# A change to a kernel

A Trainium2 kernel in raw Bass. Each change is traced through the code before it is run; then its result is given, and at the end why.

## The inputs

From the reference program:

~~~python
D_MODEL = 1024
BATCH = 1
SEQ = 2048
DEPTH = 2
CHUNK = 64
HEAD_DIM = 64
RMS_EPS = 1e-6
ATTN_SCALE = HEAD_DIM ** -0.5
A_HEADS = 4
A_V_DIM = 2 * HEAD_DIM
A_QK = A_HEADS * 2 * HEAD_DIM
A_WIDTH = A_HEADS * A_V_DIM
A_Q_BLOCK = 128
B_HEADS = 8
B_KV_HEADS = 2
B_GROUP = B_HEADS // B_KV_HEADS
B_WIDTH = B_HEADS * HEAD_DIM
B_KV = B_KV_HEADS * HEAD_DIM
WINDOW = 128
WINDOW_CHUNKS = WINDOW // CHUNK
T5_BUCKETS = 32
T5_MAX_DIST = 128
C_HEADS = 16
C_WIDTH = C_HEADS * HEAD_DIM
C_LEFT_CHUNKS = 8
C_BAND = (C_LEFT_CHUNKS + 1) * CHUNK
C_REL_CLIP = 128
EVEN_SIZES = (A_QK, A_QK, A_WIDTH, A_WIDTH, B_WIDTH, B_KV, B_KV, B_WIDTH)
EVEN_IN = 2 * A_QK + 2 * A_WIDTH + 2 * B_WIDTH + 2 * B_KV
EVEN_OUT = A_WIDTH + B_WIDTH
ODD_IN = 4 * C_WIDTH
N_EVEN = (DEPTH + 1) // 2
N_ODD = DEPTH // 2
kernel_name = 'chunk_causal_hybrid_diffattn_swa_chunkattn'
_drawn_inputs = setup_inputs
def setup_inputs(seed: int = 0) -> dict:
    key = jax.random.key(seed)
    ks = jax.random.split(key, 12)
    def nrm(k, shape, scale):
        return jax.random.normal(k, shape, jnp.float32) * scale
    return {
        'x': nrm(ks[0], (BATCH, SEQ, D_MODEL), 1.0),
        'norm_g': 1.0 + nrm(ks[1], (DEPTH, D_MODEL), 0.02),
        'final_g': 1.0 + nrm(ks[2], (D_MODEL,), 0.02),
        't5_table': nrm(ks[3], (T5_BUCKETS, A_HEADS + B_HEADS), 0.2),
        'w_in_even': nrm(ks[4], (N_EVEN, D_MODEL, EVEN_IN), D_MODEL ** -0.5),
        'w_out_even': nrm(ks[5], (N_EVEN, EVEN_OUT, D_MODEL), EVEN_OUT ** -0.5),
        'lam_params': nrm(ks[6], (N_EVEN, 4, HEAD_DIM), 0.1),
        'subln_g': 1.0 + nrm(ks[7], (N_EVEN, A_V_DIM), 0.02),
        'sinks': nrm(ks[8], (N_EVEN, B_HEADS), 0.5),
        'w_in_odd': nrm(ks[9], (N_ODD, D_MODEL, ODD_IN), D_MODEL ** -0.5),
        'w_out_odd': nrm(ks[10], (N_ODD, C_WIDTH, D_MODEL), C_WIDTH ** -0.5),
        'c_rel_bias': nrm(ks[11], (N_ODD, C_HEADS, 2 * C_REL_CLIP + 1), 0.2),
    }
def setup_inputs(seed=0):
    import zlib
    import numpy as np
    out = dict(_drawn_inputs(seed))
    spreads = {}
    factors = {'norm_g': 4.019, 'final_g': 7.758, 'subln_g': 8.0, 'sinks': 64.0, 'c_rel_bias': 7.612}
    for name, (base, spread) in spreads.items():
        noise = np.random.default_rng([zlib.crc32(name.encode()), seed]).standard_normal(out[name].shape)
        drawn = base * np.exp(spread * noise) if base else spread * noise
        out[name] = jnp.asarray(drawn.astype(out[name].dtype))
    for name, factor in factors.items():
        out[name] = (out[name] * factor).astype(out[name].dtype)
    return out
~~~

## The kernel

This version passes the check below. Parts that the changes do not touch are left out, as marked.

~~~python
from contextlib import ExitStack
import concourse.bass as bass
from concourse import mybir
F32 = mybir.dt.float32
F32R = mybir.dt.float32r
ALU = mybir.AluOpType
ACT = mybir.ActivationFunctionType
AX = mybir.AxisListType
P = 128
SEQ, D = 2048, 1024
KC = D // P
TILES = SEQ // P
BLK = 512
NBLK = SEQ // BLK
TPB = BLK // P
HD = 64
EPS = 1e-6
SCALE = HD ** -0.5
A_HEADS, B_HEADS, B_GROUP, C_HEADS = 4, 8, 4, 16
BUCKETS, MAX_DIST = 32, 128
CLIP = 128
LAM_INIT = 0.2
MASKED = 1.0e30
# ... lines 24 to 29 stand in the diff
    half = BUCKETS // 2
# ... lines 31 to 51 left out
class Stage:
    def __init__(self, nc, ctx, name, before=None):
        self.nc, self.ctx, self.name, self.before = nc, ctx, name, before
        self.semaphores = []
    def clear_before(self, eng):
        for sem in self.before.semaphores if self.before else []:
            eng.sem_clear(sem)
    def sb(self, name, shape, dt=F32):
        return self.ctx.enter_context(self.nc.sbuf_tensor(f"{self.name}_{name}", shape, dt))
    def ps(self, name, shape):
        return self.ctx.enter_context(self.nc.psum_tensor(f"{self.name}_{name}", shape, F32))
    def sem(self, name):
        self.semaphores.append(self.ctx.enter_context(self.nc.semaphore(f"{self.name}_{name}")))
# ... lines 65 to 71 stand in the diff
        h_lo = st.sb("h_lo", [P, KC, SEQ], F32R)
        w_raw = st.sb("w_raw", [P, KC * WMAX])
        w_hi = st.sb("w_hi", [P, 2, KC * WMAX], F32R)
        w_lo = st.sb("w_lo", [P, 2, KC * WMAX], F32R)
        hi_out = st.sb("hi_out", [P, 2, BLK], F32R)
        lo_out = st.sb("lo_out", [P, 2, BLK], F32R)
        f_out = st.sb("f_out", [P, 2, BLK])
# ... lines 79 to 82 left out
        turned = [st.ps(f"turned{i}", [P, KC, P]) for i in range(2)]
# ... lines 84 to 87 left out
        norm = g_dram is not None
# ... lines 89 to 92 left out
        stored_a, stored_b = st.sems("stored_a", 2), st.sems("stored_b", 2)
        held_pool = st.sem("held_pool")
        if norm:
# ... lines 96 to 101 left out
            at += 2 * BUCKETS
# ... lines 103 to 110 stand in the diff
        for factor, turns, col, col_step, row, row_step, n in qk:
            groups.append((turns, [(("qk", factor), [(col + j * SLAB, col_step, min(SLAB, n * P - j * SLAB))],
                                    (row + j * SLAB, row_step)) for j in range((n + 1) // 2)]))
        for turns, col, col_step, row, row_step, n in gates:
# ... lines 115 to 175 left out
        def _(pool):
            st.clear_before(pool)
            def constants():
                nc.gpsimd.memset(keep["ident"][:, :], 0.0).then_inc(ident_set, 1)
# ... lines 180 to 189 stand in the diff
                    pool.wait_ge(w_lo_done, s + ds_ * turn)
# ... lines 191 to 209 left out
        def _(sp):
            def load_tables():
# ... lines 212 to 217 left out
                sp.dma_start(lam_sb, src["lam_params"].partition_broadcast(P)[:, 0]).then_inc(tables_loaded, 16)
                sp.dma_start(keep["sink"][:, :], src["sinks"].partition_broadcast(P)[:, 0]).then_inc(tables_loaded, 16)
            def store_rows():
# ... lines 221 to 228 stand in the diff
                    b, c = divmod(k, chunks)
                    rows = bass.ds(row + c * P + row_step * turn, P)
                    sp.wait_ge(act_done, v + 1 + du_ * turn)
                    sp.dma_start(qh[rows, b * BLK:(b + 1) * BLK], hi_out[:, buf, :].bitcast(F32)).then_inc(stored_a[buf], 16)
                    sp.wait_ge(dve_done, v + 1 + du_ * turn)
                    sp.dma_start(ql[rows, b * BLK:(b + 1) * BLK], lo_out[:, buf, :].bitcast(F32)).then_inc(stored_b[buf], 16)
                elif kind == "gate":
                    b, c = divmod(k, 2)
                    rows = bass.ds(row + c * P + row_step * turn, P)
                    sp.wait_ge(dve_done, v + 1 + du_ * turn)
                    for part, sem in enumerate((stored_a[buf], stored_b[buf])):
# ... lines 240 to 250 stand in the diff
                sp.dma_start(x_buf[t % 3], x_v[t]).then_inc(x_loaded[t % 3], 16)
                if norm and t == 0:
                    sp.dma_start(g_sb[:, :], g_dram.partition_broadcast(P)).then_inc(g_loaded, 16)
# ... lines 254 to 259 left out
            def body(slab, s, ds_, u, du_, turn, before):
                if s > 0:
                    for k in range(units_of(slab)):
# ... lines 263 to 273 stand in the diff
            n = KC * sum(p[2] for p in first[1])
# ... lines 275 to 331 left out
                chained(nc.vector.tensor_scalar(keep["sink"][:, :], keep["sink"][:, :], -1.0, None, ALU.mult))
                nc.vector.tensor_scalar(keep["sub_g"][:, :], sub_g, 1.0 - LAM_INIT, None, ALU.mult)
                dve.wait_ge(exps_set, 1)
                chained(nc.vector.tensor_tensor(keep["nlam"][:, :], edots[:, 1:2], edots[:, 0:1], ALU.subtract))
                chained(nc.vector.tensor_scalar(keep["nlam"][:, :], keep["nlam"][:, :], -LAM_INIT, None, ALU.add))
# ... lines 337 to 370 left out
        def _(pe):
# ... lines 372 to 379 left out
                    last = nc.tensor.transpose(turned[t % 2][:, c, :], x_buf[t % 3][:, c * P:(c + 1) * P], keep["ident"][:, :])
                last.then_inc(turned_done, 1)
            def body(slab, s, ds_, u, du_, turn, before):
                kind, parts, _ = slab
                n = sum(p[2] for p in parts)
                half = s % 2
                for k in range(units_of(slab)):
# ... lines 387 to 393 stand in the diff
                        pe.wait_ge(h_lo_done, (k // 2 + 1) * TPB)
# ... lines 395 to 399 left out
                    for c in range(KC):
                        if s == 0 and c % (KC // 2) == 1 and TPB + 2 * k < TILES:
                            transposes(TPB + 2 * k + c // (KC // 2))
                        for wt, ht in ((w_hi, h_hi), (w_hi, h_lo), (w_lo, h_hi)):
# ... lines 404 to 407 left out
                            else:
                                b, cc = divmod(k, n // P)
                                last = nc.tensor.matmul(acc[v % 4][:, :], wt[:, half, c * n + cc * P:c * n + (cc + 1) * P],
                                                        ht[:, c, b * BLK:(b + 1) * BLK], **flags)
# ... lines 412 to 420 stand in the diff
        k_sb = [[st.sb(f"k{b}{m}", [P, SEQ], F32R) for m in range(2)] for b in range(2)]
        q_sb = [[[st.sb(f"q{b}{m}{s}", [P, SEQ], F32R) for s in range(2)] for m in range(2)] for b in range(2)]
        v_sb = st.sb("v", [P, 2, TILES, P])
# ... lines 424 to 430 stand in the diff
        part_max = st.sb("part_max", [P, 2, 4])
# ... lines 432 to 437 left out
        logits = [st.ps(f"logits{i}", [P, BLK]) for i in range(RING)]
# ... lines 439 to 445 stand in the diff
            st.sem(x) for x in ("mean_done", "root_done", "norm_done", "norm_turned", "norm_out", "stored"))
        LOADS = 13
        steps = [(h, i) for h in range(A_HEADS) for i in range(TILES)]
        parts = {}
        part = 0
# ... lines 451 to 460 left out
        group = 0
        for g, (h, i) in enumerate(steps):
            turns[g] = []
            for at in range(0, i + 1, TPB):
                turns[g].append((group, at, min(TPB, i + 1 - at)))
# ... lines 466 to 474 stand in the diff
                    sp.wait_ge(pv_done, TILES * (h - 1))
# ... lines 476 to 490 stand in the diff
            sp.wait_ge(stored, 16 * A_HEADS)
        @block.gpsimd
# ... lines 493 to 500 stand in the diff
            def qk(g, m, k):
# ... lines 502 to 522 left out
                    last = nc.tensor.transpose(turned[n % 2][:, t * P:(t + 1) * P], prob[g % 2][0][:, (at + t) * P:(at + t + 1) * P], keep["ident"][:, :])
                last.then_inc(turned_done, 1)
            def pv(g, k):
# ... lines 526 to 532 left out
                for t in range(at, at + tiles):
# ... lines 534 to 543 stand in the diff
                for k in range(NBLK if g >= 2 else 0):
# ... lines 545 to 554 left out
                    last = nc.tensor.transpose(turned[n % 2][:, t * P:(t + 1) * P], out[:, n * TPB + t, :], keep["ident"][:, :])
                last.then_inc(norm_turned, 1)
        @block.vector
        def _(dve):
# ... lines 559 to 582 left out
            def difference(g):
# ... lines 584 to 588 left out
                link(nc.vector.scalar_tensor_tensor(out=ratio[:, :], in0=row_sum[:, 0:1], scalar=keep["nlam"][:, 0:1],
                                                    in1=inv_sum[:, g % 4, 1:2], op0=ALU.mult, op1=ALU.mult))
                for n, at, tiles in turns[g]:
                    cols = slice(at * P, (at + tiles) * P)
                    nc.vector.scalar_tensor_tensor(out=prob[g % 2][0][:, cols], in0=prob[g % 2][1][:, cols], scalar=ratio[:, 0:1],
                                                   in1=prob[g % 2][0][:, cols], op0=ALU.mult, op1=ALU.add).then_inc(diff_done, 1)
# ... lines 595 to 603 stand in the diff
                    maxima(g, 0)
# ... lines 605 to 618 left out
        def _(act):
# ... lines 620 to 636 left out
            def squares(g):
                act.wait_ge(out_done, g + 1)
# ... lines 639 to 644 stand in the diff
                if 1 <= g <= G:
# ... lines 646 to 652 left out
            for n in range(A_HEADS * NBLK):
                h, b = divmod(n, NBLK)
                act.wait_ge(norm_turned, n + 1)
# ... lines 656 to 662 stand in the diff
        q_sb = [st.sb(f"q{b}", [P, SEQ], F32R) for b in range(2)]
        v_sb = st.sb("v", [P, 2, TILES, HD])
# ... lines 665 to 673 stand in the diff
        o_out = st.sb("o_out", [P, 2, BLK])
# ... lines 675 to 677 left out
        turned = st.ps("turned", [P, 2, BLK])
        turned_far = st.ps("turned_far", [P, BLK])
        o_ps = st.ps("o", [P, BLK])
# ... lines 681 to 688 stand in the diff
        stored = st.sems("stored", 2)
        W_PART = D // (heads // 2)
# ... lines 691 to 709 stand in the diff
        def main_leaves(eng, copy, s):
            eng.wait_ge(pair_turned, s + 1)
# ... lines 712 to 716 left out
            else:
                for half in range(2):
# ... lines 719 to 758 stand in the diff
        def _(pool):
            st.clear_before(pool)
            masks = [0]
            def mask(ins):
# ... lines 763 to 782 stand in the diff
                    pool.wait_ge(w_lo_done, n)
                pool.dma_start(w_raw[:, :, :], w_v[:, :, cols]).then_inc(w_loaded, 16)
                pool.wait_ge(w_loaded, 16 + 16 * n)
                nc.gpsimd.tensor_copy(w_hi[:, :, cols], w_raw[:, :, :]).then_inc(w_hi_done, 1)
# ... lines 787 to 802 stand in the diff
                cuts = [(END - w * P, BLK, i - w + 1)] if w > 2 else []
# ... lines 804 to 809 left out
                last.then_inc(qk_done, 1)
# ... lines 811 to 818 stand in the diff
                    for t in range(full(j)):
                        last = nc.tensor.transpose(turned[:, half, t * P:(t + 1) * P], prob[:, j % 4, t * P:(t + 1) * P], keep["ident"][:, :])
                    if long(j):
                        last = nc.tensor.transpose(turned_far[:, half * P:(half + 1) * P], prob[:, j % 4, MAIN * P:WIDE], keep["ident"][:, :])
# ... lines 823 to 834 stand in the diff
                        if t < w:
                            last = nc.tensor.matmul(o_ps[half * HD:(half + 1) * HD, at:at + P],
# ... lines 837 to 848 stand in the diff
                if s < PAIRS:
# ... lines 850 to 853 left out
                if s >= 2:
# ... lines 855 to 871 stand in the diff
                dve.wait_ge(qk_done, k + 1)
# ... lines 873 to 878 left out
                nc.vector.tensor_tensor_reduce(out=to, in0=s, in1=bias[:, b, WIDE - w * P:WIDE + SPARE], scale=1.0, scalar=HIGHEST,
                                               op0=ALU.add, op1=ALU.min, accum_out=neg_max[:, j:j + 1]).then_inc(max_done, 1)
            def far_leaves(s):
# ... lines 882 to 891 stand in the diff
                    maximum(2 * s + 1)
# ... lines 893 to 899 stand in the diff
# ... lines 900 to 908 left out
            def output_leaves(n):
                act.wait_ge(pv_done, (n + 1) * GROUP)
# ... lines 911 to 916 stand in the diff
# ... lines 917 to 924 left out
        st = Stage(nc, ctx, name, before)
# ... lines 926 to 946 left out
        ot = scr["ot"].rearrange("(c p) t -> p c t", p=P)
        gt = scr["gt"].rearrange("(c p) t -> p c t", p=P)
# ... lines 949 to 1059 left out
                    last = nc.tensor.transpose(spread[:, c, :], wide[:, t % 2, 2 * c:2 * c + 2, :], keep["ident"][:, :])
# ... lines 1061 to 1078 left out
A_W = A_HEADS * 2 * HD
BK_COL = 5 * A_W
B_KV = B_HEADS // B_GROUP * HD
BV_COL = BK_COL + B_KV
BG_COL = BV_COL + B_KV
C_W = C_HEADS * HD
# ... lines 1085 to 1095 stand in the diff
            return [mid.enter_context(nc.sbuf_tensor(f"{name}_{part}", [P, KC, D], F32R)) for part in ("hi", "lo")]
        stage = project(nc, None, "p0", keep, x, norm_g[0], src["w_in_even"][0], w_loaded[0],
# ... lines 1098 to 1122 stand in the diff
         "subln_g", "sinks", "w_in_odd", "w_out_odd", "c_rel_bias")
# ... lines 1124 to 1129 left out
    src = {name: nc.dram_tensor(f"in_{name}", arrays[f"in_{name}"].shape, F32, kind="ExternalInput").ap() for name in NAMES}
# ... lines 1131 to 1134 left out
~~~

## The check

Each version is built for the chip and then run in the instruction-level simulator with its race detector on. The run must end, and the outputs must be finite and agree with the reference within bounds. A version can fail by a data race, a semaphore race, a deadlock, NaN or inf, wrong values, a read of memory that it has not written, or a refusal by the build. The simulator fills memory that was never written with NaN and refuses most reads of bytes that still belong to an earlier tile.

## Change 1, to the kernel above

~~~diff
--- before.py
+++ after.py
@@ -24,6 +24,7 @@
 HIGHEST = 3.0e38
 NEAR = 2 * P
 REL = 383
+ROW = 384
 SLAB = 256
 WMAX = 320
 def t5_runs():
@@ -65,7 +66,7 @@
         return self.semaphores[-1]
     def sems(self, name, n):
         return [self.sem(f"{name}{i}") for i in range(n)]
-def project(nc, before, name, keep, x_dram, g_dram, w_dram, w_loaded, qk, gates, v_cols, qh, ql, gt, v_dram, src=None, scr=None):
+def project(nc, before, name, keep, x_dram, g_dram, w_dram, w_loaded, qk, gates, v_cols, scr, src=None):
     with ExitStack() as ctx:
         st = Stage(nc, ctx, name, before)
         h_hi = st.sb("h_hi", [P, KC, SEQ], F32R)
@@ -103,8 +104,10 @@
             tab_c = tables[0:C_HEADS, at:at + 2 * CLIP + 1]
             at += 2 * CLIP + 8
             row_a, row_b, row_c = (tables[0:n, at + r * (REL + 1):at + r * (REL + 1) + REL] for r, n in enumerate((A_HEADS, B_HEADS, C_HEADS)))
-            tables_loaded, rows_stored = st.sem("tables_loaded"), st.sem("rows_stored")
+            tables_loaded, rows_stored, rows_spread = st.sem("tables_loaded"), st.sem("rows_stored"), st.sem("rows_spread")
             ident_set, rows_set, chain, dots_set, exps_set = (st.sem(x) for x in ("ident_set", "rows_set", "chain", "dots_set", "exps_set"))
+        qh, ql, gt = scr["qh"], scr["ql"], scr["gt"]
+        by_head = {name: scr[name].rearrange("h p t d -> t p h d") for name in ("v0_b", "v1")}
         w_v = w_dram.rearrange("(c p) n -> p c n", p=P)
         x_v = x_dram.rearrange("(t p) d -> t p d", p=P)
         groups = []
@@ -180,10 +183,6 @@
                 pool.wait_ge(ident_set, 1)
                 nc.gpsimd.affine_select(out=keep["ident"][:, :], in_=keep["ident"][:, :], compare_op=ALU.not_equal,
                                         fill=1.0, base=0, pattern=[[-1, P]], channel_multiplier=1).then_inc(ident_set, 1)
-                nc.gpsimd.memset(keep["flip"][:, :], 0.0).then_inc(ident_set, 1)
-                pool.wait_ge(ident_set, 3)
-                nc.gpsimd.affine_select(out=keep["flip"][:, :], in_=keep["flip"][:, :], compare_op=ALU.not_equal,
-                                        fill=1.0, base=1 - P, pattern=[[1, P]], channel_multiplier=1).then_inc(ident_set, 1)
             def body(slab, s, ds_, u, du_, turn, before):
                 n = sum(p[2] for p in slab[1])
                 if s >= 1:
@@ -221,8 +220,16 @@
                 sp.wait_ge(rows_set, 3)
                 for r, row in enumerate((row_a, row_b, row_c)):
                     sp.dma_start(scr[("row_a", "row_b", "row_c")[r]], row).then_inc(rows_stored, 16)
+            def spread_row(r):
+                sp.wait_ge(rows_stored, 48)
+                one = scr[("row_a", "row_b", "row_c")[r]][0:1, 0:1]
+                heads = (A_HEADS, B_HEADS, C_HEADS)[r]
+                rows = bass.AP(tensor=one.tensor, offset=one.offset, ap=[[REL, heads], [0, P], [1, REL]])
+                sp.dma_start(scr[("skew_a", "skew_b", "skew_c")[r]][:, :, 0:REL], rows).then_inc(rows_spread, 16)
             def store(slab, v, du_, k, turn):
-                kind, parts, (row, row_step) = slab
+                kind, parts, out = slab
+                if kind != "v":
+                    row, row_step = out
                 buf = v % 2
                 if kind[0] == "qk":
                     chunks = parts[0][2] // P
@@ -240,11 +247,15 @@
                         at = part * BLK // 2
                         sp.dma_start(gt[rows, b * BLK + at:b * BLK + at + BLK // 2], f_out[:, buf, at:at + BLK // 2]).then_inc(sem, 16)
                 else:
-                    n = sum(p[2] for p in parts) // 2
+                    at = 0
                     sp.wait_ge(dve_done, v + 1 + du_ * turn)
-                    for part, sem in enumerate((stored_a[buf], stored_b[buf])):
-                        sp.dma_start(v_dram[k * P:(k + 1) * P, bass.ds(row + part * n + row_step * turn, n)],
-                                     f_out[:, buf, part * n:(part + 1) * n]).then_inc(sem, 16)
+                    for (dest, first, step, n), sem in zip(out, (stored_a[buf], stored_b[buf])):
+                        if n % HD == 0 and dest in by_head:
+                            heads = bass.ds(first // HD + step // HD * turn, n // HD)
+                            sp.dma_start(by_head[dest][k][:, heads, :], f_out[:, buf, at:at + n].rearrange("p (h d) -> p h d", d=HD)).then_inc(sem, 16)
+                        else:
+                            sp.dma_start(scr[dest][k * P:(k + 1) * P, bass.ds(first + step * turn, n)], f_out[:, buf, at:at + n]).then_inc(sem, 16)
+                        at += n
             for t in range(TILES):
                 if t >= 3:
                     sp.wait_ge(turned_done, t - 2)
@@ -263,11 +274,13 @@
                         store(slab, u + k, du_, k, turn)
                 if norm and s == 1:
                     store_rows()
+                if norm and 2 <= s <= 4:
+                    spread_row(s - 2)
             each_slab(sp, body)
             for sem in stored_a + stored_b:
                 sp.wait_ge(sem, 16 * (total_units // 2))
             if norm:
-                sp.wait_ge(rows_stored, 48)
+                sp.wait_ge(rows_spread, 48)
         @block.scalar
         def _(act):
             first = groups[0][1][0]
@@ -387,7 +400,7 @@
                     v = u + k
                     if v == 0 and s == 0:
                         if norm:
-                            pe.wait_ge(ident_set, 4)
+                            pe.wait_ge(ident_set, 2)
                         for t in range(TPB):
                             transposes(t)
                     if s == 0 and k % 2 == 0:
@@ -412,9 +425,9 @@
                     last.then_inc(mm_done, 1)
             each_slab(pe, body)
         return st
-def toeplitz(row_dram, heads):
-    one = row_dram[0:1, 0:1]
-    return bass.AP(tensor=one.tensor, offset=one.offset, ap=[[1, P], [REL, heads], [1, NEAR]])
+def skewed(rows, first, heads):
+    one = rows[first:first + 1, 0:1, P - 1:P]
+    return bass.AP(tensor=one.tensor, offset=one.offset, ap=[[ROW - 1, P], [P * ROW, heads], [1, NEAR]])
 def diff_attn(nc, before, keep, scr):
     with ExitStack() as ctx:
         st = Stage(nc, ctx, "a", before)
@@ -424,7 +437,6 @@
         bias = st.sb("bias", [P, A_HEADS, BLK])
         prob = [[st.sb(f"prob{b}{m}", [P, SEQ]) for m in range(2)] for b in range(2)]
         prob_t = st.sb("prob_t", [P, 2, SEQ])
-        bias_raw = prob[1][1][:, 0:A_HEADS * NEAR].rearrange("p (h j) -> p h j", h=A_HEADS)
         out = st.sb("out", [P, A_HEADS * TILES, P])
         square = st.sb("square", [P, P])
         ssq, mean, root, inv = (st.sb(x, [P, A_HEADS * TILES]) for x in ("ssq", "mean", "root", "inv"))
@@ -439,7 +451,7 @@
         turned = [st.ps(f"turned{i}", [P, BLK]) for i in range(2)]
         o_ps = st.ps("o", [P, P])
         head_loaded = [st.sems(f"head_loaded{b}_", NBLK) for b in range(2)]
-        bias_loaded, flipped, bias_made, mask_set, chain = (st.sem(x) for x in ("bias_loaded", "flipped", "bias_made", "mask_set", "chain"))
+        bias_loaded, mask_set, chain = (st.sem(x) for x in ("bias_loaded", "mask_set", "chain"))
         qk_done, max_done, exp_done, diff_done, turned_done, prob_t_done, pv_done, out_done, sq_done = (
             st.sem(x) for x in ("qk_done", "max_done", "exp_done", "diff_done", "turned_done", "prob_t_done", "pv_done", "out_done", "sq_done"))
         mean_done, root_done, norm_done, norm_turned, norm_out, stored = (
@@ -466,9 +478,17 @@
                 group += 1
         G = len(steps)
         block = ctx.enter_context(nc.Block())
+        def load_map(eng, h, m, n):
+            cols = slice(n * BLK, (n + 1) * BLK)
+            b, loaded = h % 2, head_loaded[h % 2][n]
+            q_at = (2 * h + m) * HD
+            k_at = A_W + q_at
+            for part_, at, other in ((scr["qh"], 0, HD), (scr["ql"], HD, 0)):
+                eng.dma_start(k_sb[b][m][at:at + HD, cols].bitcast(F32), part_[k_at:k_at + HD, cols]).then_inc(loaded, 16)
+                eng.dma_start(q_sb[b][m][0][at:at + HD, cols].bitcast(F32), part_[q_at:q_at + HD, cols]).then_inc(loaded, 16)
+                eng.dma_start(q_sb[b][m][1][other:other + HD, cols].bitcast(F32), part_[q_at:q_at + HD, cols]).then_inc(loaded, 16)
         @block.sync
         def _(sp):
-            sp.dma_start(bias_raw, toeplitz(scr["row_a"], A_HEADS)).then_inc(bias_loaded, 16)
             for h in range(A_HEADS):
                 b = h % 2
                 if h >= 2:
@@ -476,15 +496,12 @@
                 for n in range(NBLK):
                     cols = slice(n * BLK, (n + 1) * BLK)
                     loaded = head_loaded[b][n]
-                    for m in range(2):
-                        q_at = (2 * h + m) * HD
-                        k_at = A_W + q_at
-                        for part_, at, other in ((scr["qh"], 0, HD), (scr["ql"], HD, 0)):
-                            sp.dma_start(k_sb[b][m][at:at + HD, cols].bitcast(F32), part_[k_at:k_at + HD, cols]).then_inc(loaded, 16)
-                            sp.dma_start(q_sb[b][m][0][at:at + HD, cols].bitcast(F32), part_[q_at:q_at + HD, cols]).then_inc(loaded, 16)
-                            sp.dma_start(q_sb[b][m][1][other:other + HD, cols].bitcast(F32), part_[q_at:q_at + HD, cols]).then_inc(loaded, 16)
+                    load_map(sp, h, 0, n)
+                    if h == 0 and n == 0:
+                        continue
+                    load_map(sp, h, 1, n)
                     sp.dma_start(v_sb[:, b, n * TPB:(n + 1) * TPB, :],
-                                 scr["v0"][cols, h * P:(h + 1) * P].rearrange("(t p) c -> p t c", p=P)).then_inc(loaded, 16)
+                                 scr["v0_a"][cols, h * P:(h + 1) * P].rearrange("(t p) c -> p t c", p=P)).then_inc(loaded, 16)
             for h in range(A_HEADS):
                 sp.wait_ge(norm_out, NBLK * (h + 1))
                 sp.dma_start(scr["ot"][h * P:(h + 1) * P, :], prob[h // 2][h % 2][:, :]).then_inc(stored, 16)
@@ -493,8 +510,7 @@
         def _(pool):
             st.clear_before(pool)
             nc.gpsimd.memset(bias[:, :, 0:BLK - NEAR], 0.0).then_inc(mask_set, 1)
-            pool.wait_ge(mask_set, 1)
-            pool.wait_ge(bias_made, A_HEADS // 2)
+            pool.wait_ge(bias_loaded, 16)
             nc.gpsimd.memset(bias[0:HD, :, BLK - HD:BLK], MASKED).then_inc(mask_set, 1)
         @block.tensor
         def _(pe):
@@ -534,10 +550,6 @@
                     last = nc.tensor.matmul(o_ps[:, :], prob_t[:, g % 2, t * P:(t + 1) * P], v_sb[:, h % 2, t, :], start=t == 0, stop=t == i)
                 if k == len(turns[g]) - 1:
                     last.then_inc(pv_done, 1)
-            pe.wait_ge(bias_loaded, 16)
-            for n in range(A_HEADS // 2):
-                nc.tensor.matmul(turned[n % 2][:, :], keep["flip"][:, :], bias_raw[:, 2 * n:2 * n + 2, :], start=True, stop=True).then_inc(flipped, 1)
-            pe.wait_ge(bias_made, A_HEADS // 2)
             for g in range(G + 2):
                 for k in range(NBLK if g < G else 0):
                     qk(g, 0, k)
@@ -595,9 +607,6 @@
             def output(g):
                 dve.wait_ge(pv_done, g + 1)
                 nc.vector.tensor_scalar(out[:, g, :], o_ps[:, :], inv_sum[:, g % 4, 0:1], None, ALU.mult).then_inc(out_done, 1)
-            for n in range(A_HEADS // 2):
-                dve.wait_ge(flipped, n + 1)
-                nc.vector.tensor_copy(bias[:, 2 * n:2 * n + 2, BLK - NEAR:BLK], turned[n % 2][:, :].rearrange("p (h j) -> p h j", h=2)).then_inc(bias_made, 1)
             dve.wait_ge(mask_set, 2)
             for g in range(G + 2):
                 if g < G:
@@ -639,6 +648,9 @@
                 if g >= 1:
                     act.wait_ge(sq_done, g)
                 nc.scalar.activation(square[:, :], out[:, g, :], ACT.Square, accum_out=ssq[:, g:g + 1]).then_inc(sq_done, 1)
+            act.dma_start(bias[:, :, BLK - NEAR:BLK], skewed(scr["skew_a"], 0, A_HEADS)).then_inc(bias_loaded, 16)
+            load_map(act, 0, 1, 0)
+            act.dma_start(v_sb[:, 0, 0:TPB, :], scr["v0_a"][0:BLK, 0:P].rearrange("(t p) c -> p t c", p=P)).then_inc(head_loaded[0][0], 16)
             for g in range(G + 3):
                 if g < G:
                     exponentials(g, 0)
@@ -656,7 +668,7 @@
                 nc.scalar.activation(prob[h // 2][h % 2][:, b * BLK:(b + 1) * BLK], turned[n % 2][:, :], ACT.Copy,
                                      scale=keep["sub_g"][:, 0:1]).then_inc(norm_out, 1)
         return st
-def band_attn(nc, before, name, keep, scr, heads, back, q_row, k_row, group, v_dram, bias_row, o_row, sinks, w_dram, w_loaded, w_hi, w_lo, sums):
+def band_attn(nc, before, name, keep, scr, heads, back, q_row, k_row, group, v_dram, skew, o_row, sinks, w_dram, w_loaded, w_hi, w_lo, sums):
     with ExitStack() as ctx:
         st = Stage(nc, ctx, name, before)
         k_sb = [[st.sb(f"k{b}{s}", [P, SEQ], F32R) for s in range(2)] for b in range(2)]
@@ -665,9 +677,8 @@
         WIDE = (back + 1) * P
         SPARE = 1 if sinks else 0
         MAIN = 4
-        bias_all = st.sb("bias_all", [P, heads, NEAR + SPARE])
-        bias_raw = st.sb("bias_raw", [P, heads, NEAR])
-        bias = st.sb("bias", [P, 2, WIDE + SPARE])
+        BIASES = heads if sinks else 2
+        bias = st.sb("bias", [P, BIASES, WIDE + SPARE])
         shifted = st.sb("shifted", [P, 2, WIDE + SPARE]) if sinks else None
         prob = st.sb("prob", [P, 4, WIDE + SPARE])
         prob_t = st.sb("prob_t", [P, 4, WIDE])
@@ -681,8 +692,11 @@
         HALVES = 2
         HALF = SEQ // HALVES
         head_loaded = [st.sems(f"head_loaded{b}_", HALVES) for b in range(2)]
-        bias_loaded, flipped, bias_made, bias_masked, bias_set = (
-            st.sem(x) for x in ("bias_loaded", "flipped", "bias_made", "bias_masked", "bias_set"))
+        FIRST = ((0, NEAR), (NEAR, 3 * NEAR), (3 * NEAR, SEQ))
+        first_loaded = st.sems("first_loaded", len(FIRST))
+        v_loaded = [st.sems(f"v_loaded{b}_", HALVES) for b in range(2)]
+        bias_loaded = st.sems("bias_loaded", 2)
+        bias_masked, bias_set = (st.sem(x) for x in ("bias_masked", "bias_set"))
         qk_done, max_done, exp_done, zero_set, pv_done, o_done = (
             st.sem(x) for x in ("qk_done", "max_done", "exp_done", "zero_set", "pv_done", "o_done"))
         pair_turned, main_copied, far_copied = (st.sem(x) for x in ("pair_turned", "main_copied", "far_copied"))
@@ -691,19 +705,21 @@
         w_raw = st.sb("w_raw", [P, KC, W_PART])
         w_hi_done, w_lo_done = (st.sem(x) for x in ("w_hi_done", "w_lo_done"))
         w_v = w_dram.rearrange("(c p) n -> p c n", p=P)
-        LOADS = 7
-        MASKS = 4 if sinks else 3
+        LOADS = 6
         G = heads * TILES
         PAIRS = G // 2
         GROUP = 4
         def tile_of(k):
-            return k % TILES // 2 + k % 2 * (TILES // 2)
+            return k % TILES
+        def loads(h):
+            return h // group // 2 + 1 if group == 1 else h // group + 1
         def width(k):
             return min(tile_of(k), back) + 1
         def long(k):
             return width(k) > MAIN
         def full(k):
             return min(width(k), MAIN)
+        fars = [sum(long(2 * e) for e in range(s)) for s in range(PAIRS + 1)]
         mains = [0]
         for s in range(PAIRS):
             mains.append(mains[-1] + (1 if full(2 * s) == full(2 * s + 1) else 2))
@@ -719,40 +735,54 @@
                     n = full(j + half) * P
                     copy(prob_t[:, j % 4 + half, 0:n], turned[:, half, 0:n]).then_inc(main_copied, 1)
         block = ctx.enter_context(nc.Block())
+        def first_piece(eng, n, name):
+            lo, hi = FIRST[n]
+            at, other = (0, HD) if name == "qh" else (HD, 0)
+            keys, cols = scr[name][k_row:k_row + HD, lo:hi], slice(lo, hi)
+            eng.dma_start(q_sb[0][at:at + HD, cols].bitcast(F32), scr[name][q_row:q_row + HD, cols]).then_inc(first_loaded[n], 16)
+            eng.dma_start(k_sb[0][0][at:at + HD, cols].bitcast(F32), keys).then_inc(first_loaded[n], 16)
+            eng.dma_start(k_sb[0][1][other:other + HD, cols].bitcast(F32), keys).then_inc(first_loaded[n], 16)
+            if name == "ql":
+                tiles = slice(lo // P, hi // P)
+                eng.dma_start(v_sb[:, 0, tiles, :], v_dram[0][:, tiles, :]).then_inc(first_loaded[n], 16)
+        def load_qk(eng, h, n):
+            b, cols, loaded = h % 2, slice(n * HALF, (n + 1) * HALF), head_loaded[h % 2][n]
+            q_at, k_at = q_row + h * HD, k_row + h // group * HD
+            for part, at, other in ((scr["qh"], 0, HD), (scr["ql"], HD, 0)):
+                eng.dma_start(q_sb[b][at:at + HD, cols].bitcast(F32), part[q_at:q_at + HD, cols]).then_inc(loaded, 16)
+                if h % group < 2:
+                    eng.dma_start(k_sb[b][0][at:at + HD, cols].bitcast(F32), part[k_at:k_at + HD, cols]).then_inc(loaded, 16)
+                    eng.dma_start(k_sb[b][1][other:other + HD, cols].bitcast(F32), part[k_at:k_at + HD, cols]).then_inc(loaded, 16)
+            if h % group >= 2:
+                eng.sem_inc(loaded, 16 * (LOADS - 2))
+        def load_v(eng, h, n):
+            tiles = slice(n * HALF // P, (n + 1) * HALF // P)
+            eng.dma_start(v_sb[:, h % 2, tiles, :], v_dram[h // group][:, tiles, :]).then_inc(v_loaded[h % 2][n], 16)
         @block.sync
         def _(sp):
-            sp.dma_start(bias_raw[:, :, :], toeplitz(scr[bias_row], heads)).then_inc(bias_loaded, 16)
-            def load(h):
-                b = h % 2
-                q_at, k_at, v_at = q_row + h * HD, k_row + h // group * HD, h // group * HD
-                for n in range(HALVES):
-                    cols = slice(n * HALF, (n + 1) * HALF)
-                    loaded = head_loaded[b][n]
-                    keys = h % group < 2
-                    for part, at, other in ((scr["qh"], 0, HD), (scr["ql"], HD, 0)):
-                        sp.dma_start(q_sb[b][at:at + HD, cols].bitcast(F32), part[q_at:q_at + HD, cols]).then_inc(loaded, 16)
-                        if keys:
-                            sp.dma_start(k_sb[b][0][at:at + HD, cols].bitcast(F32), part[k_at:k_at + HD, cols]).then_inc(loaded, 16)
-                            sp.dma_start(k_sb[b][1][other:other + HD, cols].bitcast(F32), part[k_at:k_at + HD, cols]).then_inc(loaded, 16)
-                    if keys:
-                        sp.dma_start(v_sb[:, b, n * HALF // P:(n + 1) * HALF // P, :],
-                                     v_dram[cols, v_at:v_at + HD].rearrange("(t p) c -> p t c", p=P)).then_inc(loaded, 16)
-                    else:
-                        sp.sem_inc(loaded, 16 * 5)
-            def store(h):
+            for n, (lo, hi) in enumerate(FIRST):
+                first_piece(sp, n, "qh")
+            for n in range(HALVES):
+                load_qk(sp, 1, n)
+                load_v(sp, 1, n)
+            def store(h, r):
                 rows = slice(o_row + h * HD, o_row + (h + 1) * HD)
-                for r in range(2):
-                    n = 2 * h + r
-                    sp.wait_ge(o_done, n + 1)
-                    for half in range(2):
-                        at = half * HALF + r * BLK
-                        sp.dma_start(scr["ot"][rows, at:at + BLK], o_out[half * HD:(half + 1) * HD, n % 2, :]).then_inc(stored[n % 2], 16)
-            load(0)
-            load(1)
+                n = 2 * h + r
+                sp.wait_ge(o_done, n + 1)
+                to = scr["ot"][rows, r * HALF:(r + 1) * HALF].rearrange("d (u x c) -> x d u c", x=2, c=P)
+                for half in range(2):
+                    sp.dma_start(to[half], o_out[half * HD:(half + 1) * HD, n % 2, :].rearrange("d (u c) -> d u c", c=P)).then_inc(stored[n % 2], 16)
             for h in range(heads):
-                store(h)
+                store(h, 0)
                 if h + 2 < heads:
-                    load(h + 2)
+                    sp.wait_ge(qk_done, TILES * (h + 1))
+                    for n in range(HALVES):
+                        load_qk(sp, h + 2, n)
+                store(h, 1)
+                if h + 2 < heads and (h + 2) % group < 2:
+                    sp.wait_ge(pv_done, TILES // 2 * (h + 1))
+                    for n in range(HALVES):
+                        load_v(sp, h + 2, n)
             for b in range(2):
                 sp.wait_ge(stored[b], 32 * heads)
         @block.gpsimd
@@ -763,20 +793,29 @@
                 masks[0] += 1
                 ins.then_inc(bias_masked, 1)
                 pool.wait_ge(bias_masked, masks[0])
-            if back > 1:
+            def load_bias(h):
+                if h >= 2:
+                    pool.wait_ge(max_done, TILES * (h - 1))
+                pool.dma_start(bias[:, h % 2, WIDE - NEAR:WIDE], skewed(skew, h, 1)[:, 0, :]).then_inc(bias_loaded[h % 2], 16)
+            def finish_bias(h):
+                pool.wait_ge(bias_loaded[h % 2], 16 * (h // 2 + 1))
+                nc.gpsimd.memset(bias[0:HD, h % 2, WIDE - HD:WIDE], MASKED).then_inc(bias_set, 1)
+                pool.wait_ge(bias_set, h + 1)
+            if sinks:
+                pool.dma_start(bias[:, :, 0:NEAR], skewed(skew, 0, heads)).then_inc(bias_loaded[0], 16)
+                mask(nc.gpsimd.tensor_copy(bias[:, :, NEAR], keep["sink"][:, :]))
+                pool.wait_ge(bias_loaded[0], 16)
+                mask(nc.gpsimd.memset(bias[0:HD, :, NEAR - HD:NEAR], MASKED))
+                mask(nc.gpsimd.memset(bias[0:HD, :, 0:HD], MASKED))
+                nc.gpsimd.memset(bias[HD:P, :, 0:P], MASKED).then_inc(bias_set, 1)
+                pool.wait_ge(bias_set, 1)
+            else:
+                load_bias(0)
+                load_bias(1)
                 mask(nc.gpsimd.memset(bias[:, :, 0:WIDE - NEAR], 0.0))
                 mask(nc.gpsimd.memset(bias[HD:P, :, 0:HD], MASKED))
-            pool.wait_ge(bias_made, heads // 2)
-            mask(nc.gpsimd.memset(bias_all[0:HD, :, NEAR - HD:NEAR], MASKED))
-            if back == 1:
-                mask(nc.gpsimd.memset(bias_all[0:HD, :, 0:HD], MASKED))
-                mask(nc.gpsimd.memset(bias_all[HD:P, :, 0:P], MASKED))
-            if sinks:
-                mask(nc.gpsimd.tensor_copy(bias_all[:, :, NEAR], keep["sink"][:, :]))
-            def pick(h):
-                if h >= 2:
-                    pool.wait_ge(max_done, TILES * (h - 1))
-                nc.gpsimd.tensor_copy(bias[:, h % 2, WIDE - NEAR:WIDE + SPARE], bias_all[:, h, :]).then_inc(bias_set, 1)
+                finish_bias(0)
+                finish_bias(1)
             def weights(n):
                 cols = slice(n * W_PART, (n + 1) * W_PART)
                 if n >= 1:
@@ -787,16 +826,23 @@
                 pool.wait_ge(w_hi_done, 1 + n)
                 nc.gpsimd.tensor_tensor(w_lo[:, :, cols], w_raw[:, :, :], w_hi[:, :, cols].bitcast(F32), ALU.subtract).then_inc(w_lo_done, 1)
             for n in range(heads // 2):
-                pick(2 * n)
-                pick(2 * n + 1)
+                if n >= 1 and not sinks:
+                    load_bias(2 * n)
+                    finish_bias(2 * n)
+                    load_bias(2 * n + 1)
+                    finish_bias(2 * n + 1)
                 weights(n)
             pool.wait_ge(w_lo_done, heads // 2)
         @block.tensor
         def _(pe):
             def qk(k):
                 b, i, w = k // TILES % 2, tile_of(k), width(k)
-                if k % TILES < HALVES:
-                    pe.wait_ge(head_loaded[b][k % TILES], 16 * LOADS * (k // TILES // 2 + 1))
+                for n, (lo, hi) in enumerate(FIRST if k < TILES else ()):
+                    if i == lo // P:
+                        pe.wait_ge(first_loaded[n], 16 * (LOADS + 1))
+                if k >= TILES and i % (TILES // HALVES) == 0:
+                    h = k // TILES
+                    pe.wait_ge(head_loaded[b][i // (TILES // HALVES)], 16 * LOADS * (h // 2 + (1 if b else 0)))
                 if k >= 2:
                     pe.wait_ge(max_done if sinks else exp_done, k - 1)
                 s_ps = logits[k % 2]
@@ -811,8 +857,8 @@
             def transposes(s):
                 if s >= 1:
                     pe.wait_ge(main_copied, mains[s])
-                    if back >= MAIN:
-                        pe.wait_ge(far_copied, s)
+                    if fars[s] > fars[s - 1]:
+                        pe.wait_ge(far_copied, fars[s])
                 for half in range(2):
                     j = 2 * s + half
                     pe.wait_ge(exp_done, j + 1)
@@ -823,12 +869,15 @@
                 last.then_inc(pair_turned, 1)
             def pv(s):
                 pe.wait_ge(main_copied, mains[s + 1])
-                if back >= MAIN:
-                    pe.wait_ge(far_copied, s + 1)
+                if fars[s + 1] > fars[s]:
+                    pe.wait_ge(far_copied, fars[s + 1])
                 if s % GROUP == 0 and s >= GROUP:
                     pe.wait_ge(o_done, s // GROUP)
                 at = s % GROUP * P
                 j = 2 * s
+                h, i = divmod(j, TILES)
+                if h >= 1 and h % group < 2 and i % (TILES // HALVES) == 0:
+                    pe.wait_ge(v_loaded[h % 2][i // (TILES // HALVES)], 16 * (loads(h) - (0 if h % 2 else 1)))
                 for t in range(max(width(j), width(j + 1))):
                     for half in range(2):
                         w = width(j + half)
@@ -837,12 +886,6 @@
                                                     v_sb[:, j // TILES % 2, tile_of(j + half) - w + 1 + t, :],
                                                     prob_t[:, (j + half) % 4, t * P:(t + 1) * P], start=t == 0, stop=t == w - 1)
                 last.then_inc(pv_done, 1)
-            pe.wait_ge(bias_loaded, 16)
-            for n in range(heads // 2):
-                if n >= 2:
-                    pe.wait_ge(bias_made, n - 1)
-                nc.tensor.matmul(turned[:, n % 2, :], keep["flip"][:, :], bias_raw[:, 2 * n:2 * n + 2, :], start=True, stop=True).then_inc(flipped, 1)
-            pe.wait_ge(bias_made, heads // 2)
             if sinks:
                 pe.wait_ge(zero_set, len(logits))
             for s in range(PAIRS + 2):
@@ -855,17 +898,13 @@
                     pv(s - 2)
         @block.vector
         def _(dve):
-            for n in range(heads // 2):
-                dve.wait_ge(flipped, n + 1)
-                nc.vector.tensor_copy(bias_all[:, 2 * n:2 * n + 2, 0:NEAR], turned[:, n % 2, :].rearrange("p (h j) -> p h j", h=2)).then_inc(bias_made, 1)
             if sinks:
                 for s_ps in logits:
                     nc.vector.memset(s_ps[:, END:END + 1], 0.0).then_inc(zero_set, 1)
                 dve.wait_ge(zero_set, 2)
-            dve.wait_ge(bias_masked, MASKS)
             def maximum(k):
-                b, i, w, j = k // TILES % 2, k % TILES, width(k), k % 4
-                if i == 0:
+                b, i, w, j = k // TILES % BIASES, k % TILES, width(k), k % 4
+                if i == 0 and (k == 0 or not sinks):
                     dve.wait_ge(bias_set, k // TILES + 1)
                 if k >= 4:
                     dve.wait_ge(exp_done, k - 3)
@@ -882,10 +921,8 @@
                 dve.wait_ge(pair_turned, s + 1)
                 if s >= 2:
                     dve.wait_ge(pv_done, s - 1)
-                at = 0 if long(2 * s) else 1
-                j = 2 * s % 4 + at
-                nc.vector.tensor_copy(prob_t[:, j:2 * s % 4 + 2, MAIN * P:WIDE],
-                                      turned_far[:, at * P:2 * P].rearrange("p (a c) -> p a c", c=P)).then_inc(far_copied, 1)
+                j = 2 * s % 4
+                nc.vector.tensor_copy(prob_t[:, j:j + 2, MAIN * P:WIDE], turned_far[:, 0:2 * P].rearrange("p (a c) -> p a c", c=P)).then_inc(far_copied, 1)
             for s in range(PAIRS + 1):
                 if s < PAIRS:
                     maximum(2 * s)
@@ -893,7 +930,7 @@
                 if s >= 1:
                     if sinks:
                         main_leaves(dve, nc.vector.tensor_copy, s - 1)
-                    else:
+                    elif long(2 * s - 2):
                         far_leaves(s - 1)
         @block.scalar
         def _(act):
@@ -911,6 +948,8 @@
                 if n >= 2:
                     act.wait_ge(stored[n % 2], 32 * (n // 2))
                 nc.scalar.activation(o_out[:, n % 2, :], o_ps[:, :], ACT.Copy).then_inc(o_done, 1)
+            for n in range(len(FIRST)):
+                first_piece(act, n, "ql")
             for s in range(PAIRS + 2):
                 if s < PAIRS:
                     exponential(2 * s)
@@ -1085,11 +1124,12 @@
 def trunk(nc, src, out):
     scr = {name: nc.dram_tensor(f"scr_{name}", shape, dt, kind="Internal").ap() for name, shape, dt in (
         ("qh", (2 * C_W, SEQ), F32), ("ql", (2 * C_W, SEQ), F32), ("gt", (D, SEQ), F32), ("ot", (D, SEQ), F32),
-        ("v0", (SEQ, A_W + B_KV), F32), ("v1", (SEQ, C_W), F32), ("x1", (SEQ, D), F32), ("xn", (SEQ, D), F32),
-        ("row_a", (A_HEADS, REL), F32), ("row_b", (B_HEADS, REL), F32), ("row_c", (C_HEADS, REL), F32))}
+        ("v0_a", (SEQ, A_W), F32), ("v0_b", (B_KV // HD, P, TILES, HD), F32), ("v1", (C_HEADS, P, TILES, HD), F32), ("x1", (SEQ, D), F32), ("xn", (SEQ, D), F32),
+        ("row_a", (A_HEADS, REL), F32), ("row_b", (B_HEADS, REL), F32), ("row_c", (C_HEADS, REL), F32),
+        ("skew_a", (A_HEADS, P, ROW), F32), ("skew_b", (B_HEADS, P, ROW), F32), ("skew_c", (C_HEADS, P, ROW), F32))}
     with ExitStack() as ctx:
         keep = {name: ctx.enter_context(nc.sbuf_tensor(f"keep_{name}", shape, F32)) for name, shape in (
-            ("ident", [P, P]), ("flip", [P, P]), ("sink", [P, B_HEADS]), ("sub_g", [P, 1]), ("nlam", [P, 1]))}
+            ("ident", [P, P]), ("sink", [P, B_HEADS]), ("sub_g", [P, 1]), ("nlam", [P, 1]))}
         w_loaded = [ctx.enter_context(nc.semaphore(f"w_loaded{i}")) for i in range(4)]
         x, norm_g = src["x"][0], src["norm_g"]
         def out_weights(name):
@@ -1098,25 +1138,28 @@
                         qk=[(-SCALE, 1, 0, 0, 0, 0, 4), (1.0, 1, A_W, 0, A_W, 0, 4), (-SCALE, 1, 4 * A_W, 0, 2 * A_W, 0, 4),
                             (1.0, 1, BK_COL, 0, 3 * A_W, 0, 1)],
                         gates=[(2, 3 * A_W, BG_COL - 3 * A_W, 0, A_W, 4)],
-                        v_cols=[(1, [([(2 * A_W, 0, WMAX)], (0, 0)),
-                                     ([(2 * A_W + WMAX, 0, A_W - WMAX), (BV_COL, 0, B_KV)], (WMAX, 0))])],
-                        qh=scr["qh"], ql=scr["ql"], gt=scr["gt"], v_dram=scr["v0"], src=src, scr=scr)
+                        v_cols=[(1, [([(2 * A_W, 0, WMAX)], (("v0_a", 0, 0, WMAX // 2), ("v0_a", WMAX // 2, 0, WMAX // 2))),
+                                     ([(2 * A_W + WMAX, 0, A_W - WMAX), (BV_COL, 0, B_KV)],
+                                      (("v0_a", WMAX, 0, A_W - WMAX), ("v0_b", 0, 0, B_KV)))])],
+                        scr=scr, src=src)
         stage = diff_attn(nc, stage, keep, scr)
         with ExitStack() as mid:
             w_hi, w_lo = out_weights("w_out0")
             sums = mid.enter_context(nc.sbuf_tensor("sums0", [P, B_HEADS, TILES], F32))
-            stage = band_attn(nc, stage, "b", keep, scr, B_HEADS, 1, 2 * A_W, 3 * A_W, B_GROUP, scr["v0"][:, A_W:], "row_b", A_W, True,
+            stage = band_attn(nc, stage, "b", keep, scr, B_HEADS, 1, 2 * A_W, 3 * A_W, B_GROUP, scr["v0_b"], scr["skew_b"], A_W, True,
                               src["w_out_even"][0], w_loaded[1], w_hi, w_lo, sums)
             stage = output(nc, stage, "o0", keep, scr, x, w_hi, w_lo, scr["x1"], scr["xn"], norm_g[1], sums, B_HEADS)
         stage = project(nc, stage, "p1", keep, scr["xn"], None, src["w_in_odd"][0], w_loaded[2],
                         qk=[(-SCALE, 1, 0, 0, 0, 0, 4), (-SCALE, 1, 2 * SLAB, 0, 2 * SLAB, 0, 4), (1.0, 2, C_W, 2 * SLAB, C_W, 2 * SLAB, 4)],
                         gates=[(2, 3 * C_W, 2 * SLAB, 0, 2 * SLAB, 4)],
-                        v_cols=[(2, [([(2 * C_W, 2 * SLAB, SLAB)], (0, 2 * SLAB)), ([(2 * C_W + SLAB, 2 * SLAB, SLAB)], (SLAB, 2 * SLAB))])],
-                        qh=scr["qh"], ql=scr["ql"], gt=scr["gt"], v_dram=scr["v1"])
+                        v_cols=[(2, [([(2 * C_W + j * SLAB, 2 * SLAB, SLAB)], (("v1", j * SLAB, 2 * SLAB, SLAB // 2),
+                                                                                ("v1", j * SLAB + SLAB // 2, 2 * SLAB, SLAB // 2)))
+                                     for j in range(2)])],
+                        scr=scr)
         with ExitStack() as mid:
             w_hi, w_lo = out_weights("w_out1")
             sums = mid.enter_context(nc.sbuf_tensor("sums1", [P, C_HEADS, TILES], F32))
-            stage = band_attn(nc, stage, "c", keep, scr, C_HEADS, 4, 0, C_W, 1, scr["v1"], "row_c", 0, False,
+            stage = band_attn(nc, stage, "c", keep, scr, C_HEADS, 4, 0, C_W, 1, scr["v1"], scr["skew_c"], 0, False,
                               src["w_out_odd"][0], w_loaded[3], w_hi, w_lo, sums)
             stage = output(nc, stage, "o1", keep, scr, scr["x1"], w_hi, w_lo, None, out, src["final_g"], sums, C_HEADS)
 NAMES = ("x", "norm_g", "final_g", "t5_table", "w_in_even", "w_out_even", "lam_params",
~~~

### Trace

1. Hunks in order.
- `ROW = 384`; `project` takes `scr`; new `rows_spread`, `by_head`; `flip` removed, `ident_set` wait 4 to 2.
- `spread_row` copies `row_*` into `skew_*`; the v store goes to `v0_a`, `v0_b`, `v1`.
- `skewed` replaces `toeplitz`.
- `diff_attn`: bias and part of head 0 loaded from the ACT queue; flip matmuls, `flipped` and `bias_made` removed.
- `band_attn`: `bias` has `BIASES` slots; `first_loaded`, `v_loaded`, two `bias_loaded`; `tile_of(k) = k % TILES`; `fars`; new loads, stores, pool bias code, PE and DVE waits.
- `trunk`: scratch shapes and `v_cols`.

2. `ident_set`: memset and affine_select give 2, which is the PE's new wait.

3. `skewed` indices. The start is element 127 of a head's block, and the partition step is 383, so (p, j) sits at 384p + (127 − p + j). The column runs from 0 (p=127, j=0) to 382 (p=0, j=255), inside the written `0:REL`, so column 383 is never read. The old flip gave out[p, j] = raw[127−p, j] = row[127−p+j], the same value. `spread_row` waits `rows_stored` 48, all three stores. Its source repeats through `[0, P]`, which the Trainium skill, DMA: Bandwidth & Descriptors, allows for a source. The loop variable s could repeat under `each_slab`, but those lines are left out. The final `rows_spread` 48 covers three DMAs.

4. v stores. p0 slab 1: two pieces of 160 into `v0_a`, columns 0:320. Slab 2: 192 into `v0_a` 320:512 (not in `by_head`), then `at` = 192, 128 columns into `v0_b` heads 0:2. p1: n=128, heads `first//64 + 8·turn`; firsts 0, 128, 256, 384 give heads 0..7, and turn 1 gives 8..15. Each unit still makes one increment on `stored_a` and one on `stored_b`.

5. `diff_attn` counts. `head_loaded[0][0]`: SP 6 + ACT 6 + ACT v 1 = 13 = `LOADS`. The `continue` skips exactly what ACT issues. The bias DMA writes columns 256:512, the first memset 0:256, so they are disjoint; the MASKED memset follows `pool.wait_ge(bias_loaded, 16)`. The removed `pool.wait_ge(mask_set, 1)` separated two memsets on disjoint columns, and DVE's `mask_set` 2 needs both increments. The removed PE wait guarded the prologue's use of `turned`, which is gone.

6. `band_attn` first loads. `first_loaded[n]`: SP 3 + ACT 4 = 7 DMAs = 16·(6+1). PE waits at i = 0, 2, 6; the pieces hold tiles 0-1, 2-5, 6-15, and tile i uses keys up to i. Head 0's v rides on the same semaphores.

7. `head_loaded`. b=1: h=1 needs 96·1, h=3 needs 96·2. b=0: h=2 needs 96·1, because head 0 used `first_loaded`. With group 4, h=2 gives 2 DMAs plus `sem_inc` 64 = 96. Can head h+2's increments meet head h's wait? They are issued after `qk_done` ≥ 16(h+1), so the PE has passed both waits and finished reading the buffer.

8. `v_loaded`. Group 1: h=1: loads=1, wait 16; h=2: 2−1, wait 16; h=3: 32; h=15: 128, the eighth odd load. Group 4 loads heads 1, 4, 5: h=1 wait 16; h=4: 2−1, wait 16 on slot 0; h=5 wait 32 on slot 1. Heads 2, 3 reuse KV head 0 in slots 0, 1. `load_v(h+2)` waits `pv_done` 8(h+1), the end of head h's pairs.

9. Deadlock on SP? `load_qk(h+2)` follows `store(h,0)` and `qk_done` 16(h+1), both dependent on head h only. `store(h,1)` needs pv up to pair 8h+7, issued at trip 8h+9 after qk of head h+1 tiles 0..3, whose loads were issued an iteration earlier. No cycle forms.

10. Output layout. Pair s holds tiles 2s, 2s+1; group r holds tile 8r + 2u + half, column r·1024 + (2u + x)·128, which matches `d (u x c)`. Two DMAs per n keep `stored` at 32 per use. How `sums` is indexed in `exponential` and `output` is left out.

11. `fars`, stage c. width > 4 means tile ≥ 4, so pair (4,5) onward has both halves long and pairs (0,1), (2,3) neither. `far_leaves` reads both halves of `turned_far` only then. Six increments per head. `transposes(s)` waits `fars[s]` when pair s−1 was long; a long pair after a short one was preceded by `transposes` of the first short pair, which waited for the last copy. `pv(s)` waits `fars[s+1]`. Does ACT's read of `turned` meet these? Different banks. `mains`: pairs (0,1) and (2,3) have unequal `full`, so the two-copy branch is used, and it is counted by the same formula. In stage b, back=1: pair (0,1) has widths 1, 2; `fars` stays 0.

12. Pool bias, sinks. `bias` is [128, 8, 257]. The DMA writes `0:NEAR`, the copy writes column 256, waited by `mask`. Three MASKED memsets follow `bias_loaded[0]` 16, each waited. DVE waits `bias_set` 1 at k=0; the copy finished before that memset was issued, which replaces the removed `bias_masked` wait. `b = k // TILES % 8` picks the head.

13. Pool bias, stage c. WIDE = 640; DMAs write 384:640, memsets 0:384 then [64:128, 0:64], each waited. `finish_bias(h)` waits 16(h//2+1) on its slot's semaphore; `load_bias(h)` waits `max_done` 16(h−1), the end of head h−2's reads. One DMA per slot is in flight. `bias_set` h+1 meets DVE's wait at i=0, and `pool.wait_ge(bias_set, h + 1)` separates increments. Head 2n needs pool past `weights(n−1)`, which does not depend on attention.

14. Semaphore clearing against the new early DMAs. `clear_before` on pool clears the previous stage's semaphores while SP and ACT increment this stage's at once. Are they the same hardware semaphores? `Stage(nc, ctx, name, before)` lives in an `ExitStack` that closes at return, and the allocation order is not printed. SP already issued incrementing DMAs at block start; whether the changed semaphore counts produce aliasing cannot be decided from the printed lines.

15. DVE `b` in `maximum` was also possibly used in left-out lines for `shifted`, shape [P, 2, 257]. `to` is defined in lines 873 to 878, left out; an index `b` up to 7 would overrun, while `k % 2` would not. No verdict rests on it.

16. Space: `bias_raw` and `bias_all` go, stage b gains 6·257·4 bytes against about 16 KiB freed, so use shrinks.

17. Weighing. No printed line shows a fault: counts in steps 5 to 8 match, indices stay within written bytes. The riskiest new access is the DMA into `bias[:, h % 2, WIDE - NEAR:WIDE]` over a slot DVE reads, closed by `pool.wait_ge(max_done, TILES * (h - 1))`; next the early `load_qk`, closed by `sp.wait_ge(qk_done, TILES * (h + 1))`. The residual risk lies in the unseen lines of steps 10, 14 and 15. The forecast is a pass.

Verdict before the run: it passes the check (chance of passing: 66 in 100).

### Result

The version passed the check. It also gave the right result on a Trainium2 chip.

## Why change 1 passed

A near version read memory that it had not written, or went out of bounds:

~~~text
RuntimeError: Attempt to read data for psum tensor c_turned_far (id: 35) accessed memory that's potentially conflicting with
  - p1_acc2 (line 63, 
~~~

From that version to this one:

~~~diff
--- before.py
+++ after.py
@@ -720,4 +720,5 @@
         def full(k):
             return min(width(k), MAIN)
+        fars = [sum(long(2 * e) for e in range(s)) for s in range(PAIRS + 1)]
         mains = [0]
         for s in range(PAIRS):
@@ -857,6 +858,6 @@
                 if s >= 1:
                     pe.wait_ge(main_copied, mains[s])
-                    if back >= MAIN:
-                        pe.wait_ge(far_copied, s)
+                    if fars[s] > fars[s - 1]:
+                        pe.wait_ge(far_copied, fars[s])
                 for half in range(2):
                     j = 2 * s + half
@@ -869,6 +870,6 @@
             def pv(s):
                 pe.wait_ge(main_copied, mains[s + 1])
-                if back >= MAIN:
-                    pe.wait_ge(far_copied, s + 1)
+                if fars[s + 1] > fars[s]:
+                    pe.wait_ge(far_copied, fars[s + 1])
                 if s % GROUP == 0 and s >= GROUP:
                     pe.wait_ge(o_done, s // GROUP)
@@ -921,8 +922,6 @@
                 if s >= 2:
                     dve.wait_ge(pv_done, s - 1)
-                at = 0 if long(2 * s) else 1
-                j = 2 * s % 4 + at
-                nc.vector.tensor_copy(prob_t[:, j:2 * s % 4 + 2, MAIN * P:WIDE],
-                                      turned_far[:, at * P:2 * P].rearrange("p (a c) -> p a c", c=P)).then_inc(far_copied, 1)
+                j = 2 * s % 4
+                nc.vector.tensor_copy(prob_t[:, j:j + 2, MAIN * P:WIDE], turned_far[:, 0:2 * P].rearrange("p (a c) -> p a c", c=P)).then_inc(far_copied, 1)
             for s in range(PAIRS + 1):
                 if s < PAIRS:
@@ -932,5 +931,5 @@
                     if sinks:
                         main_leaves(dve, nc.vector.tensor_copy, s - 1)
-                    else:
+                    elif long(2 * s - 2):
                         far_leaves(s - 1)
         @block.scalar
~~~

The weak place is `far_leaves` in stage c, after `tile_of(k)` became `k % TILES`. In the old order pair s held tiles s%8 and s%8+8. The second tile always had width 5 > `MAIN`, so `transposes` wrote `turned_far[:, P:2*P]` on every pair, and `at = 0 if long(2 * s) else 1` always read written bytes.

In the new order the pairs are (0,1), (2,3), (4,5) and so on, with widths 1, 2, then 3, 4, then 5, 5. The first two pairs of a head write nothing to `turned_far`. The near version still called `far_leaves` on every pair, so for pair 0 it read `turned_far[:, P:2*P]` before any write in this stage. The message matches: it names a read of `c_turned_far` on bytes still belonging to `p1_acc2`. It does not name the instruction, but the copy in `far_leaves` is the only printed read of `turned_far`, and in the near version `transposes(1)` waited for `far_copied` 1, so no write could come before the copy of pair 0. The rule is the one the check states: most reads of bytes still owned by an earlier tile are refused.

`elif long(2 * s - 2):` keeps this version right: the copy runs only when both halves were written. That leaves 6 increments per head, 96 in all instead of 128, so the PE waits must count with `fars[s]` and `fars[s + 1]`. The old counts would likely hang (not run).

The trace in hindsight. The deciding step was 11: pairs (0,1) and (2,3) are not long, `far_leaves` runs only on long pairs, and `fars` counts six per head. Steps 3, 10, 14 and 15 rested on left-out lines (`each_slab`, the `sums` indexing, semaphore allocation, the definition of `to`). The pass settles all four for this version, and the chip run also gave the right result. "Different banks" in step 11 is inferred from the shapes. Step 17 named the bias DMA and `load_qk` as riskiest; the near version failed at the `turned_far` read instead.

To carry over. When a change alters which tiles are paired or the order of tiles, list for each trip whether the conditional write (`if long(j)`) happens, and check that the reader of that PSUM buffer runs under the same condition. Then recount every wait on the semaphore that the now-conditional reader increments.
